# A change to a kernel

A Trainium2 kernel in raw Bass. Each change is traced through the code before it is run; then its result is given, and at the end why.

## The inputs

From the reference program:

~~~python
D_MODEL = 1024
BATCH = 1
SEQ = 256
DEPTH = 2
GRID_W = 64
CTX_LEN = 256
MLA_HEADS = 8
MLA_NOPE = 64
MLA_ROPE = 32
MLA_V = 64
MLA_Q_LORA = 256
MLA_KV_LORA = 128
MLA_SCALE = (MLA_NOPE + MLA_ROPE) ** -0.5
NA_HEADS = 4
NA_HEAD_DIM = 64
NA_WIN_R = 8
NA_WIN_C = 16
NA_COL_BLOCK = 16
NA_KEY_COLS = 32
NA_SCALE = NA_HEAD_DIM ** -0.5
FT_GROUPS = 4
FT_GROUP_DIM = 64
N_EXPERTS = 16
N_GROUPS = 4
EXPERTS_PER_GROUP = N_EXPERTS // N_GROUPS
TOP_K = 2
EXPERT_FF = 256
ROPE_THETA = 10000.0
NORM_EPS = 1e-6
Q_BLOCK = 128
NEG_INF = -1e30
N_BRANCH = 3
MLA_WIDTH = MLA_HEADS * MLA_V
NA_WIDTH = NA_HEADS * NA_HEAD_DIM
FT_WIDTH = FT_GROUPS * FT_GROUP_DIM
IN_SPLITS = (MLA_Q_LORA, MLA_KV_LORA, MLA_ROPE, NA_WIDTH, NA_WIDTH, NA_WIDTH, FT_WIDTH)
IN_WIDTH = sum(IN_SPLITS)
kernel_name = 'hybrid_mla_natten_fnet_groupmoe_block'
_drawn_inputs = setup_inputs
def setup_inputs(seed: int = 0) -> dict:
    key = jax.random.key(seed)
    ks = jax.random.split(key, 32)
    cnt = [0]
    def nrm(shape, scale):
        k = ks[cnt[0]]
        cnt[0] += 1
        return jax.random.normal(k, shape, jnp.float32) * scale
    D = D_MODEL
    L = DEPTH
    return {
        'x': nrm((BATCH, SEQ, D), 1.0),
        'c': nrm((BATCH, D), 1.0),
        'ctx': nrm((BATCH, CTX_LEN, D), 1.0),
        'c_ctx': nrm((D,), 1.0),
        'w_ada': nrm((L, D, 6 * D), 0.5 * D ** -0.5),
        'b_ada': nrm((L, 6 * D), 0.02),
        'norm1_g': 1.0 + nrm((L, D), 0.05),
        'norm2_g': 1.0 + nrm((L, D), 0.05),
        'w_in': nrm((L, D, IN_WIDTH), D ** -0.5),
        'q_norm_g': 1.0 + nrm((L, MLA_Q_LORA), 0.05),
        'w_q_up': nrm((L, MLA_Q_LORA, MLA_HEADS * (MLA_NOPE + MLA_ROPE)), MLA_Q_LORA ** -0.5),
        'kv_norm_g': 1.0 + nrm((L, MLA_KV_LORA), 0.05),
        'w_kv_up': nrm((L, MLA_KV_LORA, MLA_HEADS * (MLA_NOPE + MLA_V)), MLA_KV_LORA ** -0.5),
        'na_rpb': nrm((L, NA_HEADS, 2 * NA_WIN_R - 1, 2 * NA_WIN_C - 1), 0.1),
        'w_gate': nrm((L, D, N_BRANCH * D), D ** -0.5),
        'b_gate': nrm((L, N_BRANCH * D), 0.02),
        'w_br_mla': nrm((L, MLA_WIDTH, D), MLA_WIDTH ** -0.5),
        'w_br_na': nrm((L, NA_WIDTH, D), NA_WIDTH ** -0.5),
        'w_br_ft': nrm((L, FT_WIDTH, D), FT_WIDTH ** -0.5),
        'w_out': nrm((L, D, D), D ** -0.5),
        'router_w': nrm((D, N_EXPERTS), D ** -0.5),
        'router_bias': nrm((N_EXPERTS,), 0.01),
        'w_e_gate': nrm((L, N_EXPERTS, D, EXPERT_FF), D ** -0.5),
        'w_e_up': nrm((L, N_EXPERTS, D, EXPERT_FF), D ** -0.5),
        'w_e_down': nrm((L, N_EXPERTS, EXPERT_FF, D), EXPERT_FF ** -0.5),
        'final_norm_g': 1.0 + nrm((D,), 0.05),
    }
def setup_inputs(seed=0):
    import zlib
    import numpy as np
    out = dict(_drawn_inputs(seed))
    spreads = {}
    factors = {'q_norm_g': 6.754, 'kv_norm_g': 8.0, 'na_rpb': 8.0, 'b_gate': 5.925}
    for name, (base, spread) in spreads.items():
        noise = np.random.default_rng([zlib.crc32(name.encode()), seed]).standard_normal(out[name].shape)
        drawn = base * np.exp(spread * noise) if base else spread * noise
        out[name] = jnp.asarray(drawn.astype(out[name].dtype))
    for name, factor in factors.items():
        out[name] = (out[name] * factor).astype(out[name].dtype)
    return out
~~~

## The kernel

This version passes the check below. Parts that the changes do not touch are left out, as marked.

~~~python
from contextlib import ExitStack
import concourse.bass as bass
from concourse import mybir
import numpy as np
F32 = mybir.dt.float32
F32R = mybir.dt.float32r
ALU = mybir.AluOpType
ACT = mybir.ActivationFunctionType
AX = mybir.AxisListType.X
P = 128
D = 1024
KB = D // P
S_LAT = 256
S_CTX = 256
T = S_LAT + S_CTX
DEPTH = 2
# ... lines 17 to 24 left out
FF = 256
# ... lines 26 to 29 left out
MOD = 6 * KB
# ... lines 31 to 49 left out
def build(nc, wts, xin, vecs, rope, dft, biases, out):
    ctx = ExitStack()
    with ctx:
        base = nc.sbuf_base + (-nc.sbuf_base) % 64
        at = [base]
        def place(name, shape, dt, off=None):
            size = 4 * int(np.prod(shape[1:]))
            o = at[0] if off is None else off
            if off is None:
                at[0] += size + (-size) % 32
            return nc.alloc_sbuf_tensor_at(name, shape, dt, offset=o)
        x = place("x", [P, KB, T], F32)
        h_at = at[0]
        h_hi = place("h_hi", [P, KB, T], F32R)
        h_lo = place("h_lo", [P, KB, T], F32R)
# ... lines 65 to 70 left out
        sq = place("sq", [P, 2, T], F32)
        rinv = place("rinv", [P, T], F32)
        vec = place("vec", [P, V_ALL], F32)
        ident = place("ident", [P, P], F32)
        ones = place("ones", [P, P], F32)
# ... lines 76 to 78 left out
        mod = place("mod", [P, DEPTH, MOD, 2], F32)
# ... lines 80 to 85 left out
        before = place("before", [P, P], F32)
# ... lines 87 to 90 left out
        A0 = at[0]
        K1 = 1024
# ... lines 93 to 119 left out
        htok_hi = place("htok_hi", [P, 4, D], F32R, A0 + 16 * K1)
        htok_lo = place("htok_lo", [P, 4, D], F32R, A0 + 32 * K1)
# ... lines 122 to 127 stand in the diff
        hx_lo = place("hx_lo", [P, KB, 3 * P], F32R, A0 + 44 * K1)
        shrow = place("shrow", [P, 2, D], F32, A0 + 48 * K1)
        perm = place("perm", [P, 4, 2 * P], F32R, A0 + 56 * K1)
        permT = place("permT", [P, T], F32R, A0 + 60 * K1)
# ... lines 132 to 138 left out
        sh4 = place("sh4", [P, D], F32R, A0 + 74 * K1)
        sbr = place("sbr", [P, T], F32, A0 + 78 * K1)
        s_act = place("s_act", [P, 2, FF], F32, A0 + 80 * K1)
        lrow = place("lrow", [P, T], F32, A0 + 80 * K1)
        hid = place("hid", [P, 2, FF], F32, A0 + 82 * K1)
# ... lines 144 to 147 left out
        in_slot = place("in_slot", [P, 2 * P], F32R, A0 + 78 * K1)
# ... lines 149 to 154 left out
        gsl = place("gsl", [P, 7, 4], F32, S0 + 192)
# ... lines 156 to 168 left out
        bank = [ctx.enter_context(nc.psum_tensor(f"bank{i}", [P, 512], F32)) for i in range(8)]
        def sem(name):
            return ctx.enter_context(nc.semaphore(name))
        full = [sem(f"bank_full{i}") for i in range(8)]
        free = [sem(f"bank_free{i}") for i in range(8)]
# ... lines 174 to 182 left out
        cst_in = [sem(f"cst_in{l}") for l in range(DEPTH)]
        nab_in = [sem(f"nab_in{l}") for l in range(DEPTH)]
# ... lines 185 to 202 left out
        hrows_done = sem("hrows_done")
        hrows_put = sem("hrows_put")
# ... lines 205 to 210 stand in the diff
        spread_used = sem("spread_used")
        htok_done = sem("htok_done")
# ... lines 213 to 216 left out
        nsq_done = sem("nsq_done")
        acc_done = sem("acc_done")
        sum_done = sem("sum_done")
# ... lines 220 to 246 left out
        silu_done = sem("silu_done")
# ... lines 248 to 259 left out
        def results(n, banks=None, chunk=False):
            got = []
            for i in range(n):
                b = banks[i] if banks else turn[0] % 8
                if not banks:
                    turn[0] += 1
                got.append((b, held[b]))
                if chunk:
                    of_chunk[b].append(held[b])
                held[b] += 1
            return got
# ... lines 271 to 284 left out
            na.sort(key=lambda it: (it[1] // 2, it[2], it[1]))
            return got + na
# ... lines 287 to 293 stand in the diff
            s["qss"], s["kvss"] = results(1), results(1)
            s["nak"], s["navu"] = results(2, chunk=True), results(4, chunk=True)
            s["qup"], s["kup"], s["vup"], s["ftp"], s["fto"] = [], [], [], [], []
            for g in range(4):
                s["qup"] += results(1) + results(1, chunk=(g == 3))
# ... lines 299 to 329 left out
            shares = [(0, 1), (2, 3), (4,), (5,), (6,)] if l == 0 else [(0, 1), (2,), (3,), (4,)]
            n_step = 4 * len(shares)
            s["n_ext"], s["n_unit"], s["shares"], s["n_step"] = n_ext, n_unit, shares, n_step
# ... lines 333 to 341 stand in the diff
            for p, units in enumerate(shares):
                for a, u_ in enumerate(units):
# ... lines 344 to 353 stand in the diff
        pairs += [(rest[i], rest[i + 1]) for i in range(0, len(rest), 2)]
        ada = [at_ for pair in pairs for at_ in pair]
        groups = [[m] for m in range(n_early)] + [list(range(m, m + 4)) for m in range(n_early, len(pairs), 4)]
        group_of = {m: (gi, r) for gi, g in enumerate(groups) for r, m in enumerate(g)}
# ... lines 358 to 361 left out
        first = {}
# ... lines 363 to 368 left out
        for l in range(DEPTH):
            n_step = plan[l]["n_step"]
# ... lines 371 to 406 left out
        for p, slot_ in enumerate(ring_slot):
            ring_prev.append(last_in.get(slot_))
            ring_turn.append(ring_slot[:p].count(slot_))
            last_in[slot_] = p
# ... lines 411 to 417 stand in the diff
            return rows0[:, g % 2, :] if g < n_early else rows[:, g % 2, :]
        def up_chunk(l, i):
            return first["moe", l] + (3 * i - 1 if i else 0)
        def down_chunk(l, i):
            return first["moe", l] + min(3 * i + 4, 3 * plan[l]["n_step"] - 1)
        def step_halves(l, i):
            got = []
            if i < plan[l]["n_step"]:
                got += range(2 * up_chunk(l, i), 2 * up_chunk(l, i) + 4)
            if i > 0:
                got += range(2 * down_chunk(l, i - 1), 2 * down_chunk(l, i - 1) + 2)
# ... lines 429 to 441 stand in the diff
        block = ctx.enter_context(nc.Block())
        @block.sync
        def _(sp):
            sp.dma_start(vec[:], vecs).then_inc(vec_in, 16)
            def load(p, src):
                if ring_prev[p] is not None:
                    kind, n = stream[ring_prev[p]]
                    if kind == "ada":
                        sp.wait_ge(ada_used, n + 1)
                    else:
                        sp.wait_ge(w_used, 2 * n + 2)
                sp.dma_start(raw[:, ring_slot[p], :], src).then_inc(raw_full[ring_slot[p]], 16)
            for a in range(4):
# ... lines 455 to 460 stand in the diff
                elif isinstance(home[n], int):
                    load(p, wts[home[n]])
                else:
                    l, u, c = home[n]
                    if (l, u) not in groups:
                        if u < 2:
                            sp.wait_ge(gx_done, 2 * l + u + 1)
                        groups[l, u] = sp.value_load(group_of_step[0:1, u:u + 1], min_val=0, max_val=N_GRP - 1)
                    load(p, wts[bass.ds(groups[l, u] * 12 + c, 1)].rearrange("o p n -> (o p) n"))
            for a in range(4):
                sp.wait_ge(y_done, 2 * a + 2)
                sp.dma_start(out[:, 2 * a:2 * a + 2, :], x[:, 2 * a:2 * a + 2, 0:S_LAT]).then_inc(y_out, 16)
            sp.wait_ge(y_out, 64)
        @block.gpsimd
        def _(pool):
            nc.gpsimd.memset(ident[:], 0.0).then_inc(consts, 1)
            nc.gpsimd.memset(ones[:], 1.0).then_inc(consts, 1)
# ... lines 478 to 498 left out
            for l in range(DEPTH):
# ... lines 500 to 510 left out
                nt, ns = (4, 2) if l == 0 else (2, 1)
                L = plan[l]
                n_unit = L["n_unit"]
                if l == 0:
# ... lines 515 to 517 left out
                    for u_ in range(2, n_unit):
                        pool.dma_start(by_slot[u_ * P:(u_ + 1) * P, :], zeros[:]).then_inc(zeros_put, 16)
# ... lines 520 to 529 left out
                    nc.gpsimd.memset(in_slot[:].bitcast(F32), 0.0).then_inc(sh4_clear, 1)
# ... lines 531 to 539 left out
                pool.wait_ge(slot_i_done, l + 1)
                pool.wait_ge(g4_done, l + 1)
# ... lines 542 to 548 stand in the diff
                for t in range(nt):
                    pool.wait_ge(hrows_done, t0 + t + 1)
# ... lines 551 to 556 left out
                for u_ in range(n_unit - 1):
                    for b, was in L["Y"][u_]:
                        pool.wait_ge(free[b], was + 1)
                    pool.dma_start(y_by_slot[l][u_ * P:(u_ + 1) * P, :], yring[:, u_ % 2, :]).then_inc(y_put[u_ % 2], 16)
                for a in range(2):
                    pool.wait_ge(y_put[a], 16 * (3 * l + (n_unit - 1) // 2))
                for t in range(nt):
                    pool.indirect_dma_start(yt[:, t, :], None, y_by_slot[l], bass.IndirectOffsetOnAxis(slot_y[:, t:t + 1], 0))\
                        .then_inc(yt_in, 16)
        @block.scalar
        def _(act):
            n_sq = [0]
            n_norm = [0]
            def half_high(g):
# ... lines 571 to 575 left out
                nc.scalar.copy(w_hi[:, g % N_HI, :], raw[:, ring_slot[c], o:o + HALF]).then_inc(hi_done, 1)
# ... lines 577 to 581 left out
            def square(src):
# ... lines 583 to 585 left out
                nc.scalar.activation(sq[:, n % 2, 0:src.shape[-1]], src, ACT.Square).then_inc(sq_done, 1)
# ... lines 587 to 605 left out
            def block_squares(res, blocks, nt):
                for kb, (b, was) in zip(blocks, res):
                    act.wait_ge(free[b], was + 1)
                    block_square(kb, nt)
# ... lines 610 to 614 left out
            def copies(l, nt):
                n0 = l * KB
                for kb in range(KB):
# ... lines 618 to 627 left out
                    for st in range(nt // S_LAT):
                        c = slice(st * S_LAT, (st + 1) * S_LAT)
                        ins = nc.scalar.activation(h_hi[:, kb, c], tmp[:, kb % 2, c], ACT.Identity,
                                                   bias=mod[:, l, kb, st:st + 1])
# ... lines 632 to 649 left out
            for l in range(DEPTH):
# ... lines 651 to 731 left out
                def softmax(i):
                    kind, h, q0, k0, nk = its[i]
                    for qb in range(2):
                        b, was = L["S"][i][qb]
                        act.wait_ge(max_done, 2 * (n0 + i) + qb + 1)
                        nc.scalar.activation(prob[:, i % 2, qb, 0:nk * P], bank[b][:, 0:nk * P], ACT.Exp,
                                             bias=smx[:, i % 2, 2 + qb:3 + qb], scale=1.0,
# ... lines 739 to 744 left out
                def out_high(i):
                    kind, h, q0, k0, nk = its[i]
# ... lines 747 to 770 left out
                for j in range(N_MERGE):
                    M = L["merge"][j]
                    for a in range(3):
# ... lines 774 to 776 left out
                        for c in range(2):
# ... lines 778 to 781 left out
                            nc.scalar.activation(g3[:, a, c, 0:nq], bank[b][:, 0:nq], ACT.Sigmoid,
                                                 bias=vec[:, col:col + 1]).then_inc(free[b], 1)
# ... lines 784 to 789 left out
                nt, ns = nq // P, nq // S_LAT
                for j in range(N_OUT):
# ... lines 792 to 798 left out
                    if ns == 2 and j >= 2:
# ... lines 800 to 802 left out
                        nc.scalar.copy(sh4[0:4, (j - 2) * 512:(j - 1) * 512], bank[b][0:4, :]).then_inc(free[b], 1)
# ... lines 804 to 810 left out
                nc.scalar.copy(lrow[:, 0:nq], bank[b][:, 0:nq]).then_inc(lrow_done, 1)
                act.wait_ge(lrow_done, l + 1)
                act.sem_inc(free[b], 1)
                act.wait_ge(sum_done, n_norm[0])
# ... lines 815 to 823 left out
                for t in range(nt):
                    nc.scalar.activation(htok_hi[:, t, :], xtok[:, t, :], ACT.Identity, scale=rs[:, t:t + 1])\
                      .then_inc(htok_done, 1)
                preload(ACT.Silu)
                n_step, n_unit = L["n_step"], L["n_unit"]
                def slot_rows():
# ... lines 830 to 847 stand in the diff
                i0 = 0 if l == 0 else plan[0]["n_step"]
                last = n_unit - 1
# ... lines 850 to 852 left out
                def extra_high(n):
# ... lines 854 to 856 left out
                    to = h_hi[:, n, 2 * P:4 * P] if n < KB else hx_hi[:, n - KB, 0:w]
                    (nc.scalar.copy(to, bank[b][:, 0:w]) if ns == 2 else
                     nc.scalar.activation(to, bank[b][:, 0:w], ACT.Identity, bias=mod[:, l, 24 + n % KB, 0:1]))\
# ... lines 860 to 867 stand in the diff
                    act.wait_ge(full[b], nth(b, was))
                    nc.scalar.copy(hdT_hi[:, i % 2, 0:n], bank[b][:, 0:n]).then_inc(hdhi_done, 1)
                def rows_out(p):
                    chunk_done(down_chunk(l, 4 * p + 3))
                    for u_ in L["shares"][p]:
                        b, was = L["Y"][u_][0]
                        if u_ >= 2:
                            act.wait_ge(y_put[u_ % 2], 16 * (3 * l + u_ // 2))
                        nc.scalar.copy(yring[:, u_ % 2, 0:512], bank[b][:]).then_inc(free[b], 1)
                def rows_high():
                    chunk_done(down_chunk(l, n_step - 1))
                    for c, (b, was) in enumerate(L["Y"][last]):
                        nc.scalar.copy(yl_hi[:, c * 512:(c + 1) * 512], bank[b][:]).then_inc(yhi_done, 1)
                for i in range(n_step + 1):
# ... lines 882 to 902 left out
                    if i == 0:
                        b, was = L["row"][0]
                        act.wait_ge(full[b], nth(b, was))
                        nc.scalar.copy(sbr[:, 0:nq], bank[b][:, 0:nq]).then_inc(free[b], 1)
                    if 3 in blocks:
# ... lines 908 to 914 stand in the diff
            n_link = [0]
# ... lines 916 to 919 left out
            def half_low(g):
                c = at_mix[g // 2]
                o = g % 2 * HALF
                dve.wait_ge(hi_done, g + 1)
                nc.vector.tensor_tensor(lo[:, ring_slot[c], o:o + HALF], raw[:, ring_slot[c], o:o + HALF],
                                        w_hi[:, g % N_HI, :].bitcast(F32), ALU.subtract).then_inc(lo_done, 1)
# ... lines 926 to 930 left out
            def gather_square(n, kb, nt):
                dve.wait_ge(nsq_done, KB * n + kb + 1)
                if kb > 1:
                    dve.wait_ge(acc_done, acc_from(n) + kb - 1)
                nc.vector.tensor_tensor(rinv[:, 0:nt], sq[:, 0, 0:nt] if kb == 1 else rinv[:, 0:nt], sq[:, kb % 2, 0:nt],
                                        ALU.add).then_inc(acc_done, 1)
# ... lines 937 to 1031 left out
            for l in range(DEPTH):
# ... lines 1033 to 1178 left out
                for j in range(N_MERGE):
                    M = L["merge"][j]
# ... lines 1181 to 1327 left out
                def stt(out, in0, scalar, in1, op0, op1):
                    return nc.vector.scalar_tensor_tensor(out=out, in0=in0, scalar=scalar, in1=in1, op0=op0, op1=op1)
# ... lines 1330 to 1361 left out
                else:
# ... lines 1363 to 1372 left out
                    nc.vector.tensor_tensor(H(12, 0, 4), over_t(at_unit), rank, ALU.add).then_inc(free[b], 1)
                    dve.wait_ge(free[b], was + 1)
                    tt(H(12, 0, 4), H(12, 0, 4), gm, ALU.mult)
                nc.vector.tensor_reduce(slot[:, 0:nt], H(12, 0, 4), AX, ALU.add).then_inc(slot_done, 1)
                dve.wait_ge(slot_done, l + 1)
                dve.wait_ge(slots_in, l + 1)
                for t in range(nt):
                    nc.vector.tensor_scalar(perm[:, t, :], slots[:], slot[:, t:t + 1], None, ALU.is_equal).then_inc(perm_done, 1)
                n_unit, n_step = L["n_unit"], L["n_step"]
# ... lines 1382 to 1389 left out
                else:
                    stt(group_of_step[:, 1:4], past_of[:, 0:3], 1.0, ahead[:, 1:4], ALU.mult, ALU.subtract).then_inc(gx_done, 1)
                t0 = 0 if l == 0 else 4
                for t in range(nt):
                    dve.wait_ge(htok_done, t0 + t + 1)
                    nc.vector.scalar_tensor_tensor(out=htok_lo[:, t, :], in0=xtok[:, t, :], scalar=rs[:, t:t + 1],
                                                   in1=htok_hi[:, t, :].bitcast(F32), op0=ALU.mult, op1=ALU.subtract)\
                      .then_inc(htlo_done, 1)
                dve.wait_ge(htlo_done, t0 + nt)
                def unshifted(to, hi, kb, b, n):
                    if ns == 2:
# ... lines 1401 to 1410 stand in the diff
                total(H(11, 4, 1), H(11, 0, 4))
# ... lines 1412 to 1423 stand in the diff
                    ins = nc.vector.tensor_scalar(diag[:, t, :], ident[:], slot[:, t:t + 1], None, ALU.mult)
                ins.then_inc(diag_done, 1)
                if ns == 2:
# ... lines 1427 to 1434 left out
                def extra_low(n):
                    b, was = L["gx"][n]
                    w = P * len(turned_units(l, n))
                    dve.wait_ge(gxhi_done, 2 * KB * l + n + 1)
                    to, hi = ((h_lo[:, n, 2 * P:4 * P], h_hi[:, n, 2 * P:4 * P]) if n < KB else
# ... lines 1440 to 1450 stand in the diff
                    n = FF * len(L["gu"][i])
                    dve.wait_ge(hdhi_done, i0 + i + 1)
                    nc.vector.tensor_tensor(hdT_lo[:, i % 2, 0:n], bank[b][:, 0:n], hdT_hi[:, i % 2, 0:n].bitcast(F32),
                                            ALU.subtract).then_inc(free[b], 1)
                def rows_out(p):
                    chunk_done(down_chunk(l, 4 * p + 3))
                    for u_ in L["shares"][p]:
                        b, was = L["Y"][u_][1]
                        if u_ >= 2:
                            dve.wait_ge(y_put[u_ % 2], 16 * (3 * l + u_ // 2))
                        nc.vector.tensor_copy(yring[:, u_ % 2, 512:1024], bank[b][:]).then_inc(free[b], 1)
# ... lines 1462 to 1467 left out
                def onto_x(m, b, was):
                    dve.wait_ge(full[b], nth(b, was))
                    for st in range(nq // S_LAT):
                        t = slice(st * S_LAT, (st + 1) * S_LAT)
                        ins = nc.vector.scalar_tensor_tensor(
                            out=x[:, m, t], in0=bank[b][:, t], scalar=mod[:, l, 40 + m, st:st + 1],
                            in1=x[:, m, t], op0=ALU.mult, op1=ALU.add)
                    ins.then_inc(free[b], 1)
                for i in range(n_step + 1):
                    hs = step_halves(l, i)
# ... lines 1478 to 1485 stand in the diff
                        break
# ... lines 1487 to 1493 left out
                    for a in (1, 2):
                        more(hs[a])
                        if a in blocks:
# ... lines 1497 to 1505 stand in the diff
                    for g in hs[3:]:
                        more(g)
                    if i == 1:
                        b, was = L["row"][0]
# ... lines 1510 to 1519 stand in the diff
                dve.sem_inc(moe_end, 1)
            spread(last_norm, S_LAT)
            b, was = last_norm[1]
            dve.wait_ge(spread_used, DEPTH + 1)
# ... lines 1524 to 1528 left out
        def _(pe):
            n_sq = [0]
            def claim(res):
                b, was = res
                if was:
                    pe.wait_ge(free[b], was)
# ... lines 1535 to 1549 left out
            def norm_sum(res, n, nt):
                b, was = res[0]
                claim(res[0])
                pe.wait_ge(acc_done, acc_from(n + 1))
                parts = (rinv,) if n == 0 else (rinv, sq[:, 0, :], sq[:, 1, :])
                for i, part in enumerate(parts):
                    if i > 0:
                        pe.wait_ge(nsq_done, KB * n + KB - 2 + i)
                    for t in range(nt // P):
                        ins = nc.tensor.matmul(bank[b][:, t:t + 1], part[:, t * P:(t + 1) * P], ones[:, 0:1],
                                               start=(i == 0 and t == 0),
                                               stop=(part is parts[-1] and t == nt // P - 1))
                ins.then_inc(sum_done, 1)
# ... lines 1563 to 1630 left out
            for l in range(DEPTH):
# ... lines 1632 to 1814 left out
                for j in range(N_MERGE):
                    M = L["merge"][j]
# ... lines 1817 to 1914 left out
                pe.wait_ge(nsq_done, KB * n + KB)
                sums_of(sq[:, 1, :]).then_inc(sum_done, 1)
# ... lines 1917 to 1934 left out
                nc.tensor.matmul(bank[b][:, 0:4 * nt], before[:], rt[:, 7, 0:nt, 0:4], start=False, stop=True,
                                 skip_group_check=True).then_inc(full[b], 1)
# ... lines 1937 to 1941 left out
                def slot_rows():
                    b, was = L["ind"][0]
                    claim((b, was))
                    pe.wait_ge(stream_done, 1)
                    for t in range(nt):
                        o = 2 + t // 2
                        ins = nc.tensor.matmul(bank[b][0:4, 0:2 * P], of_stream[:, o:o + 4], perm[:, t, :],
# ... lines 1949 to 1983 stand in the diff
                    if a == 0:
                        for res in L["gu"][i]:
# ... lines 1986 to 1997 stand in the diff
                            wh, wl = wide(s, kb % 4, 0, 512, 512)
                            ins = three(bank[b][:], hh[:, kb, c], hl[:, kb, c], wh, wl, kb == 0, kb == KB - 1)
                    ins.then_inc(w_used, 1)
# ... lines 2001 to 2011 stand in the diff
                    j = i % 4
                    bt, wast = L["hdT"][i]
                    if j == 0:
                        for u_ in units_of(l, i):
# ... lines 2016 to 2027 left out
                def rows_turned(n):
# ... lines 2029 to 2031 left out
                    for r, u_ in enumerate(turned_units(l, n)):
                        kb = n % KB
                        ins = nc.tensor.transpose(bank[b][:, r * P:(r + 1) * P], hu[:, u_ - 2, kb * P:(kb + 1) * P], ident[:])
                    ins.then_inc(full[b], 1)
                def back_turned(m):
                    b, was = L["back"][m]
# ... lines 2038 to 2055 stand in the diff
                    pe.wait_ge(diag_done, l + 1)
                    for t in range(nt):
                        ins = nc.tensor.matmul(bank[b][:, t * P:(t + 1) * P], ones[:], diag[:, t, :], start=True, stop=True)
                    ins.then_inc(full[b], 1)
                for i in range(n_step + 1):
# ... lines 2061 to 2067 left out
                    if i < n_step:
                        for a in range(1, 4):
                            up(i, a)
                            if a in blocks:
# ... lines 2072 to 2090 stand in the diff
    return w.reshape(KB, P, n, CW).transpose(2, 1, 0, 3).reshape(n, P, CH)
def _over_rows(w):
# ... lines 2093 to 2163 left out
    full = np.where(seen, rpb[:, :, dr, dc], np.float32(NEG))
# ... lines 2165 to 2184 left out
~~~

## The check

Each version is built for the chip and then run in the instruction-level simulator with its race detector on. The run must end, and the outputs must be finite and agree with the reference within bounds. A version can fail by a data race, a semaphore race, a deadlock, NaN or inf, wrong values, a read of memory that it has not written, or a refusal by the build. The simulator fills memory that was never written with NaN and refuses most reads of bytes that still belong to an earlier tile.

## Change 1, to the kernel above

~~~diff
--- before.py
+++ after.py
@@ -122,6 +122,7 @@
         hu = place("hu", [P, 5, D], F32, A0 + 4 * K1)
         yring = place("yring", [P, 2, D], F32, A0 + 24 * K1)
         yt = place("yt", [P, 4, D], F32, A0 + 4 * K1)
+        tq = place("tq", [P, 2, T], F32, A0 + 24 * K1)
         yl_hi = place("yl_hi", [P, D], F32R, A0 + 20 * K1)
         yl_lo = place("yl_lo", [P, D], F32R, A0)
         hx_hi = place("hx_hi", [P, KB, 3 * P], F32R, A0 + 32 * K1)
@@ -205,6 +206,8 @@
         hu_in = [sem("hu_in0"), sem("hu_in1")]
         y_put = [sem("y_put0"), sem("y_put1")]
         yt_in = sem("yt_in")
+        tq_done = sem("tq_done")
+        tq_used = sem("tq_used")
         gshi_done = sem("gshi_done")
         gxhi_done = sem("gxhi_done")
         spread_done = sem("spread_done")
@@ -287,7 +290,7 @@
         norm0 = results(2, chunk=True)
         plan = []
         for l in range(DEPTH):
-            s = {"norm1": norm0 if l == 0 else results(2, chunk=True)}
+            s = {"norm1": norm0 if l == 0 else results(2, [4, 5], chunk=True)}
             n_ft = 4 if l == 0 else 2
             s["qlat"], s["kvlat"] = results(2, chunk=True), results(2, chunk=True)
             s["naq"] = results(2, chunk=True)
@@ -333,9 +336,9 @@
             s["warm"] = results(1, [1], chunk=True)
             s["rank"] = results(1, [0])
             s["ind"] = results(1, [0]) if l == 0 else []
-            s["gs"] = [results(1, [2 + kb % 6])[0] for kb in range(KB)]
-            s["row"] = results(1, [5])
-            s["gu"] = [results(2, [0, 1], chunk=True) if len(shares[i // 4]) == 2
+            s["gs"] = [results(1, [(2, 3, 6, 7)[r]])[0] for r in range(KB // 2)]
+            s["row"] = results(1, [6])
+            s["gu"] = [results(2, [0, 1] if i else [4, 5], chunk=True) if len(shares[i // 4]) == 2
                        else results(1, [i % 2], chunk=True) for i in range(n_step)]
             s["hdT"] = [results(1, [2])[0] for i in range(n_step)]
             s["Y"] = {}
@@ -344,10 +347,9 @@
                     s["Y"][u_] = results(2, [4 + 2 * a, 5 + 2 * a] if len(units) == 2 else
                                          [4 + 2 * ((len(shares) - 1 - p) % 2), 5 + 2 * ((len(shares) - 1 - p) % 2)], chunk=True)
             s["gx"] = [results(1, [3])[0] for i in range(2 * KB)]
-            s["back"] = [results(1, [(3, 6, 7, 0)[m % 4]])[0] for m in range(KB)]
-            s["back"] += [results(1, [(1, 2, 3, 6, 7, 0)[m % 6]])[0] for m in range(KB)]
+            s["back"] = [results(1, [(0, 3, 6, 7, 2, 1)[m % 6]])[0] for m in range(KB)]
             plan.append(s)
-        last_norm = results(2, chunk=True)
+        last_norm = results(2, [4, 5], chunk=True)
         n_early = 4
         pairs = [((0, p), (0, 4 + p)) for p in range(n_early)]
         rest = [(0, c) for c in range(8, N_ADA)] + [(1, c) for c in range(N_ADA)]
@@ -411,7 +413,7 @@
         def raw_wait(p):
             return raw_full[ring_slot[p]], 16 * (ring_turn[p] + 1)
         def acc_from(n):
-            return 5 * n + 2 if n else 0
+            return 7 + 5 * (n // 2) if n else 0
         def group_bank(g):
             return 6 + g % 2 if g < n_early else 7
         def group_rows(g):
@@ -429,13 +431,17 @@
             return got
         def units_of(l, i):
             return plan[l]["shares"][i // 4]
+        def parts(l, i):
+            return (0, 1) if len(units_of(l, i)) == 2 else (i % 2,)
         def halves_before(l, i):
             return sum(len(units_of(a, b)) for a in range(l + 1) for b in range(plan[a]["n_step"] if a < l else i))
         def turned_at(l, i):
             if i in (2, 3):
                 return {a: 4 * (i - 2) + a for a in range(4)}
-            if 4 <= i < 8:
+            if l == 0 and 4 <= i < 8:
                 return {a: KB + 2 * (i - 4) + a // 2 for a in (1, 3)}
+            if l > 0 and 4 <= i < 12:
+                return {1: KB + i - 4}
             return {}
         def turned_units(l, n):
             return range(2, 4) if n < KB else range(4, plan[l]["n_unit"])
@@ -455,6 +461,8 @@
                 sp.dma_start(x[:, 2 * a:2 * a + 2, :], xin[:, 2 * a:2 * a + 2, :]).then_inc(x_in[a], 16)
             groups = {}
             for p, (kind, n) in enumerate(stream):
+                if (kind, n) == ("mix", first["in", 1] + 2):
+                    sp.wait_ge(yt_in, 64)
                 if kind == "ada":
                     l, c = ada[n]
                     load(p, wts[l * N_ADA + c])
@@ -542,7 +550,7 @@
                 for t in range(nt):
                     pool.indirect_dma_start(gates_by_slot, bass.IndirectOffsetOnAxis(slot_i[:, t:t + 1], 0), g4[:, t, :], None)\
                         .then_inc(gates_put, 16)
-                pool.wait_ge(gshi_done, KB * (l + 1))
+                pool.wait_ge(gshi_done, KB // 2 * (l + 1))
                 pool.wait_ge(gates_put, 16 * (t0 + nt))
                 pool.dma_start(gsl[:, 0:n_unit, :], gates_by_slot[0:n_unit * P, :].rearrange("(u p) c -> p u c", p=P))\
                     .then_inc(gates_in, 16)
@@ -830,18 +838,20 @@
                     b, was = L["ind"][0]
                     act.wait_ge(full[b], nth(b, was))
                     nc.scalar.copy(in_slot[0:4, :], bank[b][0:4, 0:2 * P]).then_inc(free[b], 1)
-                def shifted(to, kb, b, n):
-                    if ns == 2:
-                        return nc.scalar.copy(to, bank[b][:, 0:n])
-                    return nc.scalar.activation(to, bank[b][:, 0:n], ACT.Identity, bias=mod[:, l, 24 + kb, 0:1])
                 if ns == 2:
                     slot_rows()
                 half_high(2 * s)
-                for kb in range(KB):
-                    b, was = L["gs"][kb]
+                for r in range(KB // 2):
+                    b, was = L["gs"][r]
                     act.wait_ge(full[b], nth(b, was))
-                    shifted(h_hi[:, kb, 0:2 * P], kb, b, 2 * P).then_inc(gshi_done, 1)
-                    if kb == 3:
+                    if ns == 2:
+                        ins = nc.scalar.copy(h_hi[:, 2 * r:2 * r + 2, 0:2 * P], bank[b][:].rearrange("p (k n) -> p k n", k=2))
+                    else:
+                        for kb in (2 * r, 2 * r + 1):
+                            ins = nc.scalar.activation(h_hi[:, kb, 0:2 * P], bank[b][:, kb % 2 * 2 * P:kb % 2 * 2 * P + 2 * P],
+                                                       ACT.Identity, bias=mod[:, l, 24 + kb, 0:1])
+                    ins.then_inc(gshi_done, 1)
+                    if r == 0:
                         half_high(2 * s + 1)
                 half_high(2 * s + 2)
                 half_high(2 * s + 3)
@@ -860,8 +870,8 @@
                         .then_inc(gxhi_done, 1)
                 def silu(i):
                     chunk_done(up_chunk(l, i) + 1)
-                    for a, (b, was) in enumerate(L["gu"][i]):
-                        nc.scalar.activation(s_act[:, b, :], bank[b][:, 0:FF], ACT.Silu).then_inc(silu_done, 1)
+                    for r, (b, was) in zip(parts(l, i), L["gu"][i]):
+                        nc.scalar.activation(s_act[:, r, :], bank[b][:, 0:FF], ACT.Silu).then_inc(silu_done, 1)
                 def hidden_high(i):
                     b, was = L["hdT"][i]
                     n = FF * len(L["gu"][i])
@@ -908,7 +918,13 @@
                         extra_high(blocks[3])
                     for g in hs[3:]:
                         more(g)
-                block_squares(L["back"][KB:], range(KB), T if l + 1 < DEPTH else S_LAT)
+                n_after = T if l + 1 < DEPTH else S_LAT
+                for m, (b, was) in enumerate(L["back"]):
+                    act.wait_ge(free[b], was + 1)
+                    if m >= 2:
+                        act.wait_ge(tq_done, 3 * l + m // 2)
+                    nc.scalar.activation(sq[:, m % 2, 0:n_after], x[:, m, 0:n_after], ACT.Square).then_inc(nsq_done, 1)
+                n_norm[0] += 1
             norm_root(last_norm, S_LAT)
         @block.vector
         def _(dve):
@@ -1401,10 +1417,23 @@
                         return nc.vector.tensor_tensor(to, bank[b][:, 0:n], hi.bitcast(F32), ALU.subtract)
                     return nc.vector.scalar_tensor_tensor(out=to, in0=bank[b][:, 0:n], scalar=mod[:, l, 24 + kb, 0:1],
                                                           in1=hi.bitcast(F32), op0=ALU.add, op1=ALU.subtract)
-                def gathered_low(kb):
-                    b, was = L["gs"][kb]
-                    dve.wait_ge(gshi_done, KB * l + kb + 1)
-                    unshifted(h_lo[:, kb, 0:2 * P], h_hi[:, kb, 0:2 * P], kb, b, 2 * P).then_inc(free[b], 1)
+                def gathered_low(r):
+                    b, was = L["gs"][r]
+                    dve.wait_ge(gshi_done, KB // 2 * l + r + 1)
+                    if ns == 2:
+                        ins = nc.vector.tensor_tensor(h_lo[:, 2 * r:2 * r + 2, 0:2 * P], bank[b][:].rearrange("p (k n) -> p k n", k=2),
+                                                      h_hi[:, 2 * r:2 * r + 2, 0:2 * P].bitcast(F32), ALU.subtract)
+                    else:
+                        for kb in (2 * r, 2 * r + 1):
+                            ins = stt(h_lo[:, kb, 0:2 * P], bank[b][:, kb % 2 * 2 * P:kb % 2 * 2 * P + 2 * P], mod[:, l, 24 + kb, 0:1],
+                                      h_hi[:, kb, 0:2 * P].bitcast(F32), ALU.add, ALU.subtract)
+                    ins.then_inc(free[b], 1)
+                half_low(2 * s)
+                gathered_low(0)
+                gathered_low(1)
+                half_low(2 * s + 1)
+                gathered_low(2)
+                gathered_low(3)
                 beaten(H(10, 8, 4), H(10, 0, 4))
                 link(nc.vector.scalar_tensor_tensor(out=H(11, 0, 4), in0=H(10, 8, 4), scalar=1.5, in1=H(10, 4, 4),
                                                     op0=ALU.is_le, op1=ALU.mult))
@@ -1412,12 +1441,6 @@
                 link(nc.vector.reciprocal(H(11, 5, 1), H(11, 4, 1)))
                 nc.vector.tensor_tensor(g4[:, 0:nt, :], H(11, 0, 4), H(11, 5, 1).to_broadcast([P, nt, 4]), ALU.mult)\
                     .then_inc(g4_done, 1)
-                half_low(2 * s)
-                for kb in range(4):
-                    gathered_low(kb)
-                half_low(2 * s + 1)
-                for kb in range(4, KB):
-                    gathered_low(kb)
                 half_low(2 * s + 2)
                 half_low(2 * s + 3)
                 for t in range(nt):
@@ -1440,11 +1463,11 @@
                               (hx_lo[:, n - KB, 0:w], hx_hi[:, n - KB, 0:w]))
                     unshifted(to, hi, n % KB, b, w).then_inc(free[b], 1)
                 def hidden(i):
-                    for a, (b, was) in enumerate(L["gu"][i]):
+                    for a, (r, (b, was)) in enumerate(zip(parts(l, i), L["gu"][i])):
                         u_ = units_of(l, i)[a]
                         dve.wait_ge(silu_done, halves_before(l, i) + a + 1)
-                        nc.vector.scalar_tensor_tensor(out=hid[:, b, :], in0=bank[b][:, FF:2 * FF],
-                                                       scalar=gsl[:, u_, i % 4:i % 4 + 1], in1=s_act[:, b, :],
+                        nc.vector.scalar_tensor_tensor(out=hid[:, r, :], in0=bank[b][:, FF:2 * FF],
+                                                       scalar=gsl[:, u_, i % 4:i % 4 + 1], in1=s_act[:, r, :],
                                                        op0=ALU.mult, op1=ALU.mult).then_inc(free[b], 1)
                 def hidden_low(i):
                     b, was = L["hdT"][i]
@@ -1478,8 +1501,6 @@
                     blocks = turned_at(l, i)
                     if i == n_step:
                         hidden_low(i - 1)
-                        for m in range(4, KB):
-                            onto_x(m, *L["back"][m])
                         more(hs[0])
                         rows_low()
                         more(hs[1])
@@ -1497,9 +1518,6 @@
                             extra_low(blocks[a])
                     if i == 0:
                         dve.wait_ge(gates_in, 16 * (l + 1))
-                    if i == n_step - 1:
-                        for m in range(4):
-                            onto_x(m, *L["back"][m])
                     hidden(i)
                     if 3 in blocks:
                         extra_low(blocks[3])
@@ -1510,10 +1528,16 @@
                         dve.wait_ge(free[b], was + 1)
                         nc.vector.tensor_scalar(permT[:, 0:nq], sbr[:, 0:nq], slot_of[:, last:last + 1], None,
                                                 ALU.is_equal).then_inc(permT_done, 1)
+                n_after = T if l + 1 < DEPTH else S_LAT
                 for m in range(KB):
-                    onto_x(m, *L["back"][KB + m])
-                    if 2 <= m < KB - 1:
-                        gather_square(2 * l + 2, m - 1, T if l + 1 < DEPTH else S_LAT)
+                    onto_x(m, *L["back"][m])
+                    if m >= 2 and m % 2 == 0:
+                        r = m // 2 - 1
+                        dve.wait_ge(nsq_done, KB * (2 * l + 2) + m)
+                        if r == 2:
+                            dve.wait_ge(tq_used, 3 * l + 1)
+                        nc.vector.tensor_tensor(tq[:, r % 2, 0:n_after], sq[:, 0, 0:n_after], sq[:, 1, 0:n_after], ALU.add)\
+                          .then_inc(tq_done, 1)
                 for b, was in L["back"][-2:]:
                     dve.wait_ge(free[b], was + 1)
                 dve.sem_inc(x_done, 1)
@@ -1949,35 +1973,34 @@
                                                start=(t == 0), stop=(t == nt - 1))
                     ins.then_inc(full[b], 1)
                 def gathered_high(kb):
-                    b, was = L["gs"][kb]
-                    claim((b, was))
+                    b, was = L["gs"][kb // 2]
+                    if kb % 2 == 0:
+                        claim((b, was))
+                    o = kb % 2 * 2 * P
                     for t in range(nt):
                         pe.wait_ge(htok_done, t0 + t + 1)
                         pe.wait_ge(perm_done, t0 + t + 1)
-                        nc.tensor.matmul(bank[b][:, 0:2 * P], htok_hi[:, t, kb * P:(kb + 1) * P], perm[:, t, :],
-                                         start=(t == 0), stop=False)
+                        nc.tensor.matmul(bank[b][:, o:o + 2 * P], htok_hi[:, t, kb * P:(kb + 1) * P], perm[:, t, :],
+                                         start=(kb % 2 == 0 and t == 0), stop=False, skip_group_check=True)
                 def gathered_low(kb):
-                    b, was = L["gs"][kb]
+                    b, was = L["gs"][kb // 2]
+                    o = kb % 2 * 2 * P
                     for t in range(nt):
                         pe.wait_ge(htlo_done, t0 + t + 1)
-                        ins = nc.tensor.matmul(bank[b][:, 0:2 * P], htok_lo[:, t, kb * P:(kb + 1) * P], perm[:, t, :],
-                                               start=False, stop=(ns == 1 and t == nt - 1))
+                        ins = nc.tensor.matmul(bank[b][:, o:o + 2 * P], htok_lo[:, t, kb * P:(kb + 1) * P], perm[:, t, :],
+                                               start=False, stop=(ns == 1 and t == nt - 1), skip_group_check=True)
                     if ns == 2:
                         for bn, wasn in L["ind"] + L["sh4"]:
                             pe.wait_ge(free[bn], wasn + 1)
-                        ins = nc.tensor.matmul(bank[b][:, 0:2 * P], sh4[:, kb * P:(kb + 1) * P], in_slot[:],
-                                               start=False, stop=True)
-                    ins.then_inc(full[b], 1)
-                for kb in range(6):
+                        ins = nc.tensor.matmul(bank[b][:, o:o + 2 * P], sh4[:, kb * P:(kb + 1) * P], in_slot[:],
+                                               start=False, stop=True, skip_group_check=True)
+                    if kb % 2 == 1:
+                        ins.then_inc(full[b], 1)
+                for kb in range(KB):
                     gathered_high(kb)
                 if ns == 2:
                     slot_rows()
-                for kb in range(3):
-                    gathered_low(kb)
-                gathered_high(6)
-                gathered_low(3)
-                gathered_high(7)
-                for kb in range(4, KB):
+                for kb in range(KB):
                     gathered_low(kb)
                 def up(i, a):
                     s = up_chunk(l, i) + a // 2
@@ -1986,12 +2009,12 @@
                             claim(res)
                     pe.wait_ge(lo_done, 2 * s + a % 2 + 1)
                     if i % 4 == 0 and i > 0 and a == 0:
-                        for bg, wasg in L["gx"][0:KB] if i == 4 else L["gx"]:
+                        for bg, wasg in L["gx"] if units_of(l, i)[-1] >= 4 else L["gx"][0:KB]:
                             pe.wait_ge(free[bg], wasg + 1)
                     for u_, (b, was) in zip(units_of(l, i), L["gu"][i]):
                         for kb in (2 * a, 2 * a + 1):
                             if i == 0:
-                                bg, wasg = L["gs"][kb]
+                                bg, wasg = L["gs"][kb // 2]
                                 pe.wait_ge(free[bg], wasg + 1)
                             hh, hl = (h_hi, h_lo) if u_ < 4 else (hx_hi, hx_lo)
                             c = slice(u_ % 4 * P, u_ % 4 * P + P)
@@ -2001,11 +2024,11 @@
                 def turn(i):
                     b, was = L["hdT"][i]
                     claim((b, was))
-                    for a, (bg, wasg) in enumerate(L["gu"][i]):
+                    for a, (r, (bg, wasg)) in enumerate(zip(parts(l, i), L["gu"][i])):
                         pe.wait_ge(free[bg], wasg + 1)
                         for f in range(2):
                             o = a * FF + f * P
-                            ins = nc.tensor.transpose(bank[b][:, o:o + P], hid[:, bg, f * P:(f + 1) * P], ident[:])
+                            ins = nc.tensor.transpose(bank[b][:, o:o + P], hid[:, r, f * P:(f + 1) * P], ident[:])
                     ins.then_inc(full[b], 1)
                 def down(i):
                     s = down_chunk(l, i)
@@ -2038,18 +2061,25 @@
                     claim((b, was))
                     pe.wait_ge(yt_in, 16 * (t0 + nt))
                     for t in range(nt):
-                        ins = nc.tensor.transpose(bank[b][:, t * P:(t + 1) * P], yt[:, t, m * P:(m + 1) * P], ident[:])
-                    ins.then_inc(full[b], 1)
+                        nc.tensor.matmul(bank[b][:, t * P:(t + 1) * P], yt[:, t, m * P:(m + 1) * P], ident[:],
+                                         is_transpose=True, start=(t == 0), stop=False, skip_group_check=True)
                 def back_last(m):
-                    b, was = L["back"][KB + m]
-                    claim((b, was))
+                    b, was = L["back"][m]
                     pe.wait_ge(permT_done, l + 1)
                     by, wasy = L["Y"][last][m // 4]
                     pe.wait_ge(free[by], wasy + 1)
                     c = slice(m * P, (m + 1) * P)
-                    nc.tensor.matmul(bank[b][:, 0:nq], yl_hi[:, c], permT[:, 0:nq], start=True, stop=False)
-                    nc.tensor.matmul(bank[b][:, 0:nq], yl_lo[:, c], permT[:, 0:nq], start=False, stop=True)\
+                    nc.tensor.matmul(bank[b][:, 0:nq], yl_hi[:, c], permT[:, 0:nq], start=False, stop=False, skip_group_check=True)
+                    nc.tensor.matmul(bank[b][:, 0:nq], yl_lo[:, c], permT[:, 0:nq], start=False, stop=True, skip_group_check=True)\
                         .then_inc(full[b], 1)
+                def sums_of_squares(part, stop=False):
+                    b, was = after[0]
+                    for t in range(n_after // P):
+                        ins = nc.tensor.matmul(bank[b][:, t:t + 1], part[:, t * P:(t + 1) * P], ones[:, 0:1],
+                                               start=(part_no[0] == 0 and t == 0), stop=(stop and t == n_after // P - 1),
+                                               skip_group_check=True)
+                    part_no[0] += 1
+                    return ins
                 def slot_numbers():
                     b, was = L["row"][0]
                     claim((b, was))
@@ -2072,19 +2102,26 @@
                                 rows_turned(blocks[a])
                             if i == 0 and a == 2:
                                 slot_numbers()
-                            if i == n_step - 1 and a == 2:
-                                for m in range(4):
-                                    back_turned(m)
-                    else:
-                        for m in range(4, KB):
-                            back_turned(m)
                     if i > 0:
                         down(i - 1)
-                for m in range(KB):
+                for m in range(6):
+                    back_turned(m)
+                for m in range(6):
                     back_last(m)
                 after = plan[l + 1]["norm1"] if l + 1 < DEPTH else last_norm
                 n_after = T if l + 1 < DEPTH else S_LAT
-                norm_sum(after, 2 * l + 2, n_after)
+                part_no = [0]
+                claim(after[0])
+                for r in range(3):
+                    if r < 2:
+                        back_turned(6 + r)
+                        back_last(6 + r)
+                    pe.wait_ge(tq_done, 3 * l + r + 1)
+                    sums_of_squares(tq[:, r % 2, :]).then_inc(tq_used, 1)
+                for m in (6, 7):
+                    pe.wait_ge(nsq_done, KB * (2 * l + 2) + m + 1)
+                    ins = sums_of_squares(sq[:, m % 2, :], m == 7)
+                ins.then_inc(sum_done, 1)
             norm_spread(last_norm, DEPTH, S_LAT)
 def _over_width(w):
     n = w.shape[1] // CW
~~~

### Trace

1. Hunks in order.
 - `tq`: new, 2×512×4 = 4096 bytes at A0+24K, over the first half of `yring`. New semaphores `tq_done`, `tq_used`.
 - `norm1` of layer 1 and `last_norm` go to fixed banks 4 and 5. `gs` becomes four full banks (2,3,6,7), `row` bank 6, `gu[0]` banks 4 and 5, `back` eight holds over (0,3,6,7,2,1).
 - `acc_from` is re-counted; `parts` is new; `turned_at` spreads layer 1's second half over steps 4 to 11.
 - SP gains a wait on `yt_in`. Pool's `gshi_done` wait is halved.
 - ACT: paired `gs` copies, `s_act` indexed by `r`, squares paced by `tq_done`.
 - DVE: paired lows moved ahead of the gate arithmetic, `hid` indexed by `r`, `onto_x` once per block, pair sums into `tq`.
 - PE: paired gathers, a changed `gx` wait, and `back_turned` plus `back_last` accumulating in one bank, with sums from `tq`.

2. Do the `gs` halves share a bank correctly? `start=(kb % 2 == 0 and t == 0)`: kb=0, t=0 clears the bits of the whole 2 KiB bank and writes columns 0:256. kb=1 writes 256:512 without start onto clear bits, so it overwrites. The Trainium skill's PSUM page gives exactly that idiom: start only on the first matmul, with disjoint columns. All highs precede all lows on PE, and no second start falls in a bank. `full` fires on the odd kb only, so ACT reads complete pairs; DVE follows `gshi_done` 4l+r+1. The count is 4 per layer, and Pool waits for 4, then 8. 2×256 fp32 fills one bank exactly.

3. Bank claims. gs[2] (bank 6) precedes `row` (6), which precedes Y[1] (6,7). `slot_numbers` claims bank 6 after DVE's `gathered_low(2)`. gu[0] (4,5) precedes Y[0] (4,5); `down(0)` runs in iteration 1, after gu[0] is freed by `hidden(0)`. hdT follows gs[0] in bank 2, and gx follows gs[1] in bank 3. The last unit of layer 0 has p=4, (5-1-4)%2=0, so banks 4,5; in layer 1 p=3 gives the same. `claim(after[0])` then waits for the release of bank 4. The allocation order equals the claim order.

4. Was `s_act` reuse ordered by the old bank reuse? Previously `up(1)` claimed banks 0,1, freed by `hidden(0)`. Now gu[0] is in 4,5 and gu[1] in 0,1, so that claim no longer orders ACT's silu(1) after DVE's read of `s_act[:, 0]`. Another link is `turn(0)`, which waits `free[bg]` for gu[0]. The printed loop body from `if i < n_step:` on contains no `turn`, so the call must fall in lines 2061 to 2067, ahead of up(1,1..3), since `down(0)` needs the transposed rows. silu(1) waits for the second up chunk, whose last matmuls follow it. The page on TensorE says matmuls complete in program order. That also orders `hid`: hidden(1) waits silu(1), hence after the transposes of hid. This closes on that placement.

5. `parts`: two units give (0,1); a single unit gives i%2, the old bank number. The silu and hidden zips pair equally.

6. `turned_at`, layer 1: steps 2,3 give n=0..7; steps 4..11 give 8..15. Unit 2 (i=4) and unit 3 (i=8) wait for gx[0:8] only; unit 4 (i=12) waits for all 16. Layer 0: i=4 has units (2,3), the first eight; i=8 has unit 4, all, turned at 4..7. No wait precedes its producer.

7. `acc_from`. Norm 0 adds 7; norms 1 and 3 add 5; 2 and 4 now add none. acc_from(1)=7, (2)=12, (3)=12, (4)=17. Each matches the running total at that norm.

8. The tail, layer 0. PE: turned 0..5, last 0..5, claim bank 4. DVE: onto_x 0,1,2, then waits nsq_done 18 (squares 0,1), tq[0], tq_done 1. ACT squares 2,3 wait tq_done 1; 4,5 wait 2; 6,7 wait 3. PE r=0: turned(6) claims bank 0 after onto_x(0), last(6), then reads tq[0], tq_used 1. r=1: block 7 in bank 3 after onto_x(1), reads tq[1]. DVE m=6 waits nsq 22 and tq_used 1, then rewrites tq[0]. r=2 reads it at tq_done 3. Finally sq[0], sq[1] at nsq 23 and 24. No cycle; the parts sum to all eight blocks. Layer 1 uses 3l+1=4, after three earlier uses: consistent.

9. Transposes under accumulation. `is_transpose=True, start=(t == 0)` clears the bank; t=1..3 fall on clear bits and overwrite their own 128 columns. The data are fp32, and the PSUM page says an fp32 transpose sets its bits, unlike bf16. The two `yl` matmuls without start then add. Sum = turned rows + last-unit rows, the same total as the two old onto_x passes.

10. Does SP's `yt_in` wait of 64 deadlock? It needs layer 0's four gathers, which need units 0..5 only. All layer-0 moe chunks precede `first["in", 1]` in the stream; four halves are prepared before the loop, so a look-ahead of four reaches chunks 0 and 1 of the next stage, not +2. The value 64 needs all four DMAs. The body of `more` is left out.

11. DVE reorder. `gathered_low` waits for ACT and PE, which need perm, htok, htok_lo, in_slot and sh4; none is shown to need `g4_done`. Pool reaches g4_done later, then gates; hidden(0) waits gates_in. No cycle in the printed lines.

12. Lifetime of `tq`. Writing: PE's back_turned waits yt_in, and Pool issued those gathers after `y_put`, so yring's reads are over before any onto_x. It does not meet yt (4K to 20K), yl_hi (20K to 24K) or hx_hi (from 32K). Ending: DVE increments `x_done` and `moe_end` after onto_x(7), while PE's r=1 and r=2 reads of tq come after `back_last(7)`. So those signals do not cover the tq reads. If a consumer in left-out lines 500 to 510 lets a layer-1 DMA write A0+24K..28K on those signals, that is a race. Compute writes of layer 1 sit behind sum_done, which follows the tq matmuls. The placement lines 93 to 119 and those waits are left out, so the suspicion stays possible but unshown.

13. Legality. Each DVE op in `gathered_low` has one PSUM input, the other in SBUF; `mod` is a pointer scalar. ACT reads the whole bank in 3D. All start at partition 0. `tq` in F32 with `ones` in F32 matches the old sums.

14. Weighing: every count, bank and accumulation agrees in the printed lines. The riskiest new access is PE's read of `tq`, closed on the DVE side by `tq_done` and `tq_used`, and toward layer 1 by `sum_done` for compute only. A pass is forecast, with a data race on that area the main alternative.

Verdict before the run: it passes the check (chance of passing: 66 in 100).

### Result

The version passed the check.

## Why change 1 passed

A near version deadlocked:

~~~text
DeadlockException: Deadlock detected!
simulate(): machine quiescent with 18 timeline(s) still parked — deadlock:
  core 0 I-13572: parked on SemWait { wait: SyncWait { sync_type: semaphore, id: 111, ant_name: Some("bank_free3"), wait_mode: sem_ge_imm, wait_value: Some(76), wait_reg: None }, receive_overhead_ns: 12 }
  core 0 I-14203: parked on SemWait { wait: SyncWait { sync_type: semaphore, id: 206, ant_name: Some("w_used"), wait_mode: sem_ge_imm, wait_value: Some(280), wait_reg: None }, receive_overhead_ns: 0 }
[cut]
~~~

From that version to this one:

~~~diff
--- before.py
+++ after.py
@@ -2010,5 +2010,5 @@
                     pe.wait_ge(lo_done, 2 * s + a % 2 + 1)
                     if i % 4 == 0 and i > 0 and a == 0:
-                        for bg, wasg in L["gx"][0:KB] if i == 4 else L["gx"]:
+                        for bg, wasg in L["gx"] if units_of(l, i)[-1] >= 4 else L["gx"][0:KB]:
                             pe.wait_ge(free[bg], wasg + 1)
                     for u_, (b, was) in zip(units_of(l, i), L["gu"][i]):
~~~

The deciding rule comes from the code: PE runs its queue in order, so a wait on a `gx` block's release must come after that block's `rows_turned`.

The change makes layer 1 turn one block per step: `if l > 0 and 4 <= i < 12:` returns `{1: KB + i - 4}`. Blocks 8 to 11 are therefore turned in steps 4 to 7 and blocks 12 to 15 in steps 8 to 11, each after `up(i, 1)`. The passing wait asks for all 16 blocks only when `units_of(l, i)[-1] >= 4`. In layer 1 that is first i = 12, one step after block 15. Units 2 and 3, at i = 4 and 8, ask for blocks 0 to 7, which were turned in steps 2 and 3.

The near version waited on all of `gx` whenever i was not 4. In layer 1 at i = 8, `up(8, 0)` then waits for the release of blocks 12 to 15, which the same queue turns only later. The parked `bank_free3` wait for 76 is very likely this one, since `gx` lives in bank 3. SP, parked on `w_used` for 280, would be starved by the stopped PE. Layer 0 turns all its blocks by step 7, so its i = 8 wait was safe.

The trace in hindsight. The forecast was right. Step 6 decided it: it runs layer 1's blocks through steps 4 to 11 and sets the full wait at i = 12, exactly the condition that separates the two versions. Steps 4, 10 and 12 rested on left-out lines: the place of the `turn` call, the stream order with the body of `more`, and what layer 1 places at `tq`'s bytes. The run settles steps 4 and 10 as no race or deadlock in the simulator. Step 12's possible race was not reported, so the passing version does not show it there; the chip was not run. Step 14 called the `tq` read riskiest, although the near failure lay at the `gx` wait.

To carry over. When a change spreads producers over more loop steps, list for each layer the step that issues each block, and check that every wait on the same in-order queue stands after the last block it names.
